# A change to a kernel

A Trainium2 kernel in raw Bass. Each change is traced through the code before it is run; then its result is given, and at the end why.

## The inputs

From the reference program:

~~~python
D_MODEL = 1024
BATCH = 1
SEQ = 256
DEPTH = 2
CHUNK = 64
HEAD_DIM = 64
N_Q_HEADS = D_MODEL // HEAD_DIM
GQA_GROUP = 8
N_KV_HEADS = N_Q_HEADS // GQA_GROUP
WINDOW = 128
WIN_CHUNKS = WINDOW // CHUNK
ROPE_THETA = 10000.0
CONV_CHANNELS = D_MODEL
CONV_WIDTH = 31
D_FF = 2816
FFN_CONV_WIDTH = 3
EPS = 1e-5
NEG_INF = -1e30
ATTN_W = N_Q_HEADS * HEAD_DIM
KV_W = N_KV_HEADS * HEAD_DIM
IN_PROJ = ATTN_W + 2 * KV_W + 2 * CONV_CHANNELS + 2 * D_MODEL
SPLITS = (ATTN_W, ATTN_W + KV_W, ATTN_W + 2 * KV_W, ATTN_W + 2 * KV_W + 2 * CONV_CHANNELS)
kernel_name = 'hybrid_swa_sink_conformer_conv_convffn'
_drawn_inputs = setup_inputs
def setup_inputs(seed: int = 0) -> dict:
    key = jax.random.key(seed)
    ks = jax.random.split(key, 20)
    f32 = jnp.float32
    def nrm(k, shape, scale):
        return jax.random.normal(k, shape, f32) * scale
    x = jax.random.normal(ks[0], (BATCH, SEQ, D_MODEL), f32)
    stream_offset = jax.random.randint(ks[1], (BATCH,), 0, 64, dtype=jnp.int32) * CHUNK
    positions = stream_offset[:, None] + jnp.arange(SEQ, dtype=jnp.int32)[None, :]
    return {
        'x': x,
        'positions': positions,
        'attn_norm_g': 1.0 + nrm(ks[2], (DEPTH, D_MODEL), 0.02),
        'w_in': nrm(ks[3], (DEPTH, D_MODEL, IN_PROJ), D_MODEL ** -0.5),
        'attn_sinks': nrm(ks[4], (DEPTH, N_Q_HEADS), 0.5),
        'w_attn_o': nrm(ks[5], (DEPTH, ATTN_W, D_MODEL), ATTN_W ** -0.5),
        'conv_dw_w': nrm(ks[6], (DEPTH, CONV_WIDTH, CONV_CHANNELS), CONV_WIDTH ** -0.5),
        'conv_dw_b': nrm(ks[7], (DEPTH, CONV_CHANNELS), 0.02),
        'conv_ln_g': 1.0 + nrm(ks[8], (DEPTH, CONV_CHANNELS), 0.02),
        'conv_ln_b': nrm(ks[9], (DEPTH, CONV_CHANNELS), 0.02),
        'w_conv_o': nrm(ks[10], (DEPTH, CONV_CHANNELS, D_MODEL), CONV_CHANNELS ** -0.5),
        'w_out': nrm(ks[11], (DEPTH, D_MODEL, D_MODEL), D_MODEL ** -0.5),
        'ffn_norm_g': 1.0 + nrm(ks[12], (DEPTH, D_MODEL), 0.02),
        'w_ffn_up': nrm(ks[13], (DEPTH, D_MODEL, 2 * D_FF), D_MODEL ** -0.5),
        'ffn_dw_w': nrm(ks[14], (DEPTH, FFN_CONV_WIDTH, 2 * D_FF), FFN_CONV_WIDTH ** -0.5),
        'ffn_dw_b': nrm(ks[15], (DEPTH, 2 * D_FF), 0.02),
        'w_ffn_down': nrm(ks[16], (DEPTH, D_FF, D_MODEL), D_FF ** -0.5),
        'final_norm_g': 1.0 + nrm(ks[17], (D_MODEL,), 0.02),
    }
def setup_inputs(seed=0):
    import zlib
    import numpy as np
    out = dict(_drawn_inputs(seed))
    spreads = {}
    factors = {'attn_norm_g': 4.548,
     'attn_sinks': 8.0,
     'conv_dw_b': 2.673,
     'conv_ln_g': 4.945,
     'conv_ln_b': 5.633,
     'ffn_norm_g': 2.891,
     'ffn_dw_b': 2.8,
     'final_norm_g': 2.871}
    for name, (base, spread) in spreads.items():
        noise = np.random.default_rng([zlib.crc32(name.encode()), seed]).standard_normal(out[name].shape)
        drawn = base * np.exp(spread * noise) if base else spread * noise
        out[name] = __import__('jax').numpy.asarray(drawn.astype(out[name].dtype))
    for name, factor in factors.items():
        out[name] = (out[name] * factor).astype(out[name].dtype)
    return out
~~~

## The kernel

This version passes the check below. Parts that the changes do not touch are left out, as marked.

~~~python
import concourse.bass as bass
from concourse import mybir
from contextlib import ExitStack
DEPTH, D_MODEL, SEQ = 2, 1024, 256
CHUNK, HEAD_DIM, N_HEADS, N_KV = 64, 64, 16, 2
CONV_WIDTH, D_FF = 31, 2816
THETA, EPS = 10000.0, 1e-5
P = 128
NT = D_MODEL // P
T = SEQ
FT = D_FF // P
N_CHUNKS = SEQ // CHUNK
# ... lines 13 to 17 left out
RING = 3
U_GLU, U_KV, U_Q, U_GATE = 0, 8, 9, 13
U_AO, U_CO, U_OUT, U_FFN = 21, 25, 29, 33
FFN_STEPS = FT // 2
UNITS = U_FFN + 3 * FFN_STEPS
# ... lines 23 to 28 left out
USES = UNITS // RING
PA_G, PA_CB, PA_LG, PA_LB, PA_FG = 0, 8, 16, 24, 32
# ... lines 31 to 33 left out
NPAR = PA_FW + 2 * FT * 4
# ... lines 35 to 58 left out
def hybrid_encoder(nc, x_in, pos_in, const_in, par_in, gf_in, w_in, y_out):
# ... lines 60 to 62 left out
    with ctx:
# ... lines 64 to 67 left out
        def sem(name):
            return ctx.enter_context(nc.semaphore(name))
# ... lines 70 to 73 left out
        hh, hl = sb("hh", [P, NT, T], f32r), sb("hl", [P, NT, T], f32r)
        oh, ol = sb("oh", [P, NT, T], f32r), sb("ol", [P, NT, T], f32r)
        uh, ul = sb("uh", [P, NT, T], f32r), sb("ul", [P, NT, T], f32r)
        fh, fl = oh[:, 0:4, :], ol[:, 0:4, :]
        const = sb("const", [P, NCONST])
        ones = sb("ones", [P, P])
# ... lines 80 to 88 left out
        sq = qk[:, 0:2048].rearrange("p (n t) -> p n t", n=NT)
        h32 = qk[:, 2048:4096].rearrange("p (n t) -> p n t", n=NT)
# ... lines 91 to 104 left out
        up = gate[:, 0, 0:4, :].rearrange("p (a n) t -> p a n t", a=2)
        pos_i, turns = probs[0][:, 0:2, :].bitcast(i32), probsT[0][:, 2:4, :]
        ang, aabs = sb("ang", [P, 2, P])[:, :, :], sb("aabs", [P, 2, P])[:, :, :]
        pu = [pb(f"pu{s}") for s in range(RING)]
        ps = [pb(f"ps{i}") for i in range(2)]
# ... lines 110 to 115 stand in the diff
        hi_ready = [sem(f"hi_ready{s}") for s in range(RING)]
        lo_ready = [sem(f"lo_ready{s}") for s in range(RING)]
        unit_done = [sem(f"unit_done{s}") for s in range(RING)]
# ... lines 119 to 124 stand in the diff
        quarters_done, quarters_kept = sem("quarters_done"), sem("quarters_kept")
        y_gained, y_first = sem("y_gained"), sem("y_first")
        sq_ready, stat_done, ln_done, rstd_ready = sem("sq_ready"), sem("stat_done"), sem("ln_done"), sem("rstd_ready")
        h32_ready, hh_ready, hl_ready, x_ready = sem("h32_ready"), sem("hh_ready"), sem("hl_ready"), sem("x_ready")
        glu_tanh, u_ready, conv_step = sem("glu_tanh"), sem("u_ready"), sem("conv_step")
        tap_products, products_added, pool_conv = sem("tap_products"), sem("products_added"), sem("pool_conv")
        kv_raw, rot_done, rope_ab, rope_done = sem("kv_raw"), sem("rot_done"), sem("rope_ab"), sem("rope_done")
        vt_done, v_ready = sem("vt_done"), sem("v_ready")
        s_done, mx_step, exp_done, den_step, p_ready = sem("s_done"), sem("mx_step"), sem("exp_done"), sem("den_step"), sem("p_ready")
        tr_done, pt_ready, pv_done, oh_ready, ol_ready = sem("tr_done"), sem("pt_ready"), sem("pv_done"), sem("oh_ready"), sem("ol_ready")
        xc_ready, t_ready, silu_ready, uh_ready, ul_ready = sem("xc_ready"), sem("t_ready"), sem("silu_ready"), sem("uh_ready"), sem("ul_ready")
        gate_ready, m_step = sem("gate_ready"), sem("m_step")
        down_zero, down_done, up_ready, f_conv0, f_tap, f_silu, f_ready, fh_ready, fl_ready = [
            sem(n) for n in ("down_zero", "down_done", "up_ready", "f_conv0", "f_tap", "f_silu", "f_ready", "fh_ready", "fl_ready")]
        y_ready, y_out_s = sem("y_ready"), sem("y_out")
        def uses(l, u):
            return l * USES + u // RING
        def boundary_quarters(l):
            return po[:, 1, :] if l < DEPTH - 1 else pu[0][:, 0, :]
# ... lines 144 to 149 left out
        def result_read(l, u):
            if u < U_KV:
                return u_ready, l * NT + u + 1
            if u < U_GATE:
                return rope_ab, l * 10 + 2 * (u - U_KV) + 1
            if u < U_AO:
                return gate_ready, l * NT + u - U_GATE + 1
            if u < U_CO:
# ... lines 158 to 164 stand in the diff
            def load_unit(s, at):
                sp.dma_start(raw[s][:, :], w_in[at, :, :].rearrange("a p n -> p (a n)")).then_inc(raw_in[s], 16)
            def load_piece(s, p):
                at = slice(p * PIECE, (p + 1) * PIECE)
                sp.dma_start(raw[s][:, at], w_in[s:s + 1, :, at].rearrange("a p n -> p (a n)")).then_inc(piece_in[s][p], 16)
# ... lines 170 to 179 left out
            for r in range(1, DEPTH * USES):
# ... lines 181 to 185 left out
            for p in (1, 3):
                sp.wait_ge(y_ready, p)
                sp.dma_start(y_out[:, 2 * p:2 * p + 2, :], h32[:, 2 * p:2 * p + 2, :]).then_inc(y_out_s, 16)
            sp.wait_ge(y_out_s, 16 * (NT // 2))
        @block.gpsimd
        def _(pool):
            nc.gpsimd.memset(ones[:, :], 1.0 / D_MODEL).then_inc(setup, 1)
            nc.gpsimd.memset(quarter[:, :], 1.0 / QUARTER).then_inc(setup, 1)
            nc.gpsimd.memset(upad[:, :, 0:CONV_WIDTH - 1], 0.0).then_inc(pad_zero, 1)
            def split_low(s, n):
                pool.wait_ge(hi_ready[s], hi_count(n))
                nc.gpsimd.tensor_tensor(wlo[s][:, :], raw[s][:, :], whi[s][:, :].bitcast(f32), ALU.subtract).then_inc(lo_ready[s], 1)
            def add_products(l, n):
# ... lines 199 to 201 left out
                nc.gpsimd.tensor_tensor(two_sums, two_sums, products[n % PRODUCT_BUFFERS], ALU.add).then_inc(products_added, 1)
            def end_products(l):
                n = PRODUCTS - 2
                pool.wait_ge(products_added, l * ADDITIONS + n)
                nc.gpsimd.tensor_tensor(two_sums[:, 0, :], two_sums[:, 0, :], two_sums[:, 1, :], ALU.add).then_inc(products_added, 1)
                pool.wait_ge(tap_products, l * PRODUCTS + n + 2)
                pool.wait_ge(products_added, l * ADDITIONS + n + 1)
                nc.gpsimd.tensor_tensor(cv[:, POOL_TILE, :], two_sums[:, 0, :], products[n % PRODUCT_BUFFERS][:, 0, :], ALU.add).then_inc(pool_conv, 1)
            for s in range(RING):
                for p in range(POOL_PIECES[s]):
                    at = slice(p * PIECE, (p + 1) * PIECE)
                    pool.wait_ge(hi_ready[s], p + 1)
                    nc.gpsimd.tensor_tensor(wlo[s][:, at], raw[s][:, at], whi[s][:, at].bitcast(f32), ALU.subtract).then_inc(lo_ready[s], 1)
            for l in range(DEPTH):
                for r in range(1, U_FFN // RING):
                    for s in range(RING):
                        split_low(s, l * USES + r)
                        if r * RING + s in PRODUCT_UNITS:
# ... lines 220 to 226 stand in the diff
                        split_low(s, l * USES + USES)
            pool.wait_ge(y_gained, 1)
            pool.wait_ge(rstd_ready, DEPTH * 3 + 1)
            nc.gpsimd.tensor_tensor(h32[:, 0:2, :], h32[:, 0:2, :], rstd[:, :].unsqueeze(1).to_broadcast([P, 2, T]), ALU.mult).then_inc(y_first, 1)
        @block.scalar
        def _(act):
            A = nc.scalar.activation
            act.dma_start(const[:, 0:NEARLY], const_in[:, 0:NEARLY]).then_inc(c_in, 16)
            def split_high(l, s, n):
                act.wait_ge(raw_in[s], (l * USES + n) * 16)
                act.wait_ge(unit_done[s], l * USES + n)
                A(whi[s][:, :], raw[s][:, :], ACT.Copy).then_inc(hi_ready[s], 1)
# ... lines 239 to 264 left out
            def high_piece(s, p):
                at = slice(p * PIECE, (p + 1) * PIECE)
                act.wait_ge(piece_in[s][p], 16)
                A(whi[s][:, at], raw[s][:, at], ACT.Copy).then_inc(hi_ready[s], 1)
            def load_roots():
                act.preload_act_table_set("natural_log_exp_and_others")
            def inverse_root(bank, stats, roots, out):
                act.wait_ge(stat_done, stats)
                A(lnv[:, :], bank, ACT.Ln, bias=const[:, C_EPS:C_EPS + 1]).then_inc(ln_done, 1)
                act.wait_ge(ln_done, roots)
                A(out, lnv[:, :], ACT.Exp, scale=-0.5).then_inc(rstd_ready, 1)
            def keep_quarters(bank, n):
                act.wait_ge(quarters_done, n)
                A(lnv[:, :], bank, ACT.Copy).then_inc(quarters_kept, 1)
            def gained_high(l, p, src):
                for t in (2 * p, 2 * p + 1):
                    gain = const[:, C_GAIN + l * NT + t:C_GAIN + l * NT + t + 1]
                    last = A(uh[:, t, :], src[:, t % 2, :], ACT.Copy, scale=gain)
                last.then_inc(uh_ready, 1)
            def high_pair(high, ready, before, p, src):
                act.wait_ge(h32_ready, before + 2 * p + 2)
                A(high[:, 2 * p:2 * p + 2, :], src, ACT.Copy).then_inc(ready, 1)
            def square(p):
                A(sq[:, 2 * p:2 * p + 2, :], x[:, 2 * p:2 * p + 2, :], ACT.Square).then_inc(sq_ready, 1)
# ... lines 289 to 300 left out
            inverse_root(po[:, 0, :], 1, 1, rstd[:, :])
            for p in range(NT // 2):
                if p + 2 < PIECES:
                    high_piece(1, p + 2)
                high_pair(hh, hh_ready, 0, p, down[p][:, :, :])
            for p in range(PIECES):
                high_piece(2, p)
            act.dma_start(par_all[:, NPAR:2 * NPAR], par_in[:, NPAR:2 * NPAR]).then_inc(par_in_s[1], 16)
            act.dma_start(gf[:, :], gf_in).then_inc(gf_in_s, 16)
            for l in range(DEPTH):
# ... lines 311 to 317 stand in the diff
                        next_high(l, u)
                        act.wait_ge(glu_scaled, l + 1)
                    else:
                        act.wait_ge(unit_done[u % RING], finished(l, u))
                    if i >= 2:
                        act.wait_ge(u_ready, l * NT + i - 1)
                    A(kvraw[:, i % 2, :], pu[u % RING][:, 1, :], ACT.Tanh, scale=0.5).then_inc(glu_tanh, 1)
                    if i == 0:
                        act.wait_ge(par_in_s[l], 16)
                        taps = par[:, PA_CW:PA_CW + NT * CONV_WIDTH]
                        A(taps, taps, ACT.Copy, scale=0.5).then_inc(par_ready, 1)
                    if i == NT - 1 and l == 0:
                        act.wait_ge(table, TABLE_STEPS)
                        A(sin[:, :], po[:, 1, :], ACT.Sin).then_inc(act_table, 1)
                        A(aabs, po[:, 1, :], ACT.Abs).then_inc(abs_ready, 1)
                        act.wait_ge(abs_ready, 1)
                        A(cos[:, :], aabs, ACT.Sin, scale=-1.0, bias=const[:, C_HALFPI:C_HALFPI + 1]).then_inc(act_table, 1)
                    if i > 0:
                        next_high(l, u)
                    if i == 2:
                        for pairs in (top, less_top):
                            for g in range(N_KV):
                                sinks = par[:, PA_SINK + GROUP_PAIRS * g:PA_SINK + GROUP_PAIRS * (g + 1)]
                                both = sinks.unsqueeze(1).to_broadcast([P, N_CHUNKS // 2, GROUP_PAIRS])
                                even, swapped = [pairs[:, N_CHUNKS * g + parity:N_CHUNKS * (g + 1):2, :, 1] for parity in range(2)]
                                A(even, both, ACT.Copy)
                                A(swapped[0:64], both[64:128], ACT.Copy)
                                A(swapped[64:128], both[0:64], ACT.Copy).then_inc(par_ready, 1)
                def swap_halves(n, src, tiles, scale):
                    if n:
                        act.wait_ge(rope_done, l * 10 + 2 * n)
                    for block in range(4):
                        rows, other = slice(32 * block, 32 * block + 32), slice(32 * (block ^ 1), 32 * (block ^ 1) + 32)
                        last = A(pt[rows, 0:tiles, :], src[other], ACT.Copy, scale=scale if block % 2 else -scale)
# ... lines 352 to 356 left out
                A(kvraw[:, 1, :], pu[u % RING][:, 1, :], ACT.Copy).then_inc(kv_raw, 1)
                next_high(l, u)
                for i in range(4):
# ... lines 360 to 362 left out
                    if i == 1:
                        act.wait_ge(vt_done, l + 1)
                        A(vwin[0:CHUNK, 0, :], po[0:CHUNK, 0, 0:P], ACT.Copy).then_inc(v_ready, 1)
                        A(vwin[:, 1:N_CHUNKS, :], po[:, :, :].rearrange("p a (b t) -> p (a b) t", t=P)[:, 1:N_CHUNKS, :], ACT.Copy).then_inc(v_ready, 1)
                    next_high(l, u)
                def evict_transposed(n):
                    act.wait_ge(tr_done, l * GROUPS + n + 1)
                    A(probsT[n % 2][:, :, :], pt[:, :, :].rearrange("p a (b t) -> p (a b) t", t=P), ACT.Copy).then_inc(pt_ready, 1)
                def high_of_o(n):
                    c, g = n % N_CHUNKS, n // N_CHUNKS
                    act.wait_ge(pv_done, l * GROUPS + n + 1)
                    A(oh[:, 4 * g:4 * g + 4, CHUNK * c:CHUNK * c + CHUNK], outputs, ACT.Copy).then_inc(oh_ready, 1)
                def exps(n):
# ... lines 376 to 378 left out
                    scores = ps[n % 2][:, :, :].rearrange("p a (b t) -> p (a b) t", t=P)
                    A(mass[:, n, :, 0], mass[:, n, :, 0], ACT.Exp)
                    for j in range(GROUP_PAIRS):
                        last = A(probs[n % 2][:, j, 0:keys], scores[:, j, 0:keys], ACT.Exp,
                                 bias=less_top[:, n, j, 0:1], accum_out=mass[:, n, j, 1:2])
                    last.then_inc(exp_done, 1)
                def probabilities(n):
                    keys = CHUNK if n % N_CHUNKS == 0 else P
                    act.wait_ge(den_step, (l * GROUPS + n) * 2 + 2)
                    for j in range(GROUP_PAIRS):
                        pr = probs[n % 2][:, j, 0:keys]
                        last = A(pr, pr, ACT.Copy, scale=share[:, n, j:j + 1])
                    last.then_inc(p_ready, 1)
                for i in range(NT):
# ... lines 393 to 400 left out
                        act.wait_ge(rope_done, l * 10 + 10)
                    act.wait_ge(unit_done[u % RING], finished(l, u))
                    A(gate[:, :, i, :], pu[u % RING][:, :, :], ACT.Tanh, scale=0.5).then_inc(gate_ready, 1)
                    next_high(l, u)
# ... lines 405 to 417 stand in the diff
                    act.wait_ge(t_ready, l * 4 + p + 1)
                    if p >= 2:
                        act.wait_ge(ul_ready, l * 12 + 4 + p - 1)
                    for t in (2 * p, 2 * p + 1):
                        last = A(swish[p % 2][:, t % 2, :], cv[:, t, :], ACT.Silu, scale=par[:, PA_LG + t:PA_LG + t + 1],
                                 bias=par[:, PA_LB + t:PA_LB + t + 1])
# ... lines 424 to 426 left out
                next_high(l, U_AO + 3)
                for i in range(4):
                    act.wait_ge(m_step, l * 12 + 4 + 2 * i + 2)
                    A(hh[:, 2 * i:2 * i + 2, :], pu[(U_CO + i) % RING][:, :, :], ACT.Copy, scale=0.5).then_inc(hh_ready, 1)
# ... lines 431 to 440 stand in the diff
                    act.wait_ge(up_ready, k + 1)
                    if before is not None:
                        act.wait_ge(f_ready, before)
                    for half, col in ((0, gcol), (1, vcol)):
                        A(fbuf[:, ab, half, :], up[:, ab, half, :], ACT.Identity, scale=par[:, col + 2:col + 2 + 1],
                          bias=par[:, col + 3:col + 3 + 1]).then_inc(f_conv0, 1)
# ... lines 447 to 449 left out
                    A(fbuf[:, ab, 2, :], fbuf[:, ab, 0, :], ACT.Silu).then_inc(f_silu, 1)
                def hidden_high(k, ab, parity):
                    act.wait_ge(f_ready, k + 1)
                    A(fh[:, 2 * parity + ab, :], fbuf[:, ab, 3, :], ACT.Copy).then_inc(fh_ready, 1)
                base = l * FT
                hidden_tile(base, 0, PA_FW, PA_FW + FT * 4, None, lambda: next_high(l, U_FFN))
                hidden_high(base, 0, 0)
                hidden_tile(base + 1, 1, PA_FW + 4, PA_FW + FT * 4 + 4, None, lambda: next_high(l, U_FFN + 1))
                hidden_high(base + 1, 1, 0)
                def ffn_step(j, parity, last):
# ... lines 460 to 462 left out
                    act.wait_ge(unit_done[1], l * USES + j + 11)
# ... lines 464 to 474 left out
                if l < DEPTH - 1:
                    for s in range(AHEAD):
                        split_high(l, s, USES)
                for i in range(4):
                    act.wait_ge(x_ready, l * 8 + 4 + i + 1)
                    A(sq[:, 2 * i:2 * i + 2, :], down[i][:, :, :], ACT.Square).then_inc(sq_ready, 1)
                    if l < DEPTH - 1:
                        gained_high(l + 1, i, down[i][:, :, :])
                    elif i == 0:
                        act.wait_ge(gf_in_s, 16)
# ... lines 485 to 491 stand in the diff
            act.wait_ge(y_first, 1)
            act.dma_start(y_out[:, 0:2, :], h32[:, 0:2, :]).then_inc(y_out_s, 16)
            act.wait_ge(y_ready, 2)
            act.dma_start(y_out[:, 4:6, :], h32[:, 4:6, :]).then_inc(y_out_s, 16)
        @block.vector
        def _(dve):
# ... lines 498 to 504 left out
            def angle_turns(scale, turns):
                step(V.tensor_scalar(turns, ang, 1.0 / sum(pi_parts(scale)), ROUNDING, ALU.mult, ALU.add))
                step(V.tensor_scalar(turns, turns, -ROUNDING, None, ALU.add))
            def angle_rest(scale, turns):
                for part in pi_parts(scale):
                    step(V.scalar_tensor_tensor(ang, turns, -part, ang, ALU.mult, ALU.add))
            def gained_low(l, p):
                dve.wait_ge(uh_ready, l * 12 + p + 1)
                for t in (2 * p, 2 * p + 1):
                    gain = const[:, C_GAIN + l * NT + t:C_GAIN + l * NT + t + 1]
                    last = V.scalar_tensor_tensor(ul[:, t, :], down[p][:, t % 2, :], gain, uh[:, t, :].bitcast(f32),
                                                  ALU.mult, ALU.subtract)
                last.then_inc(ul_ready, 1)
            def normalise(l):
                dve.wait_ge(rstd_ready, l * 3 + 1)
                def low(p):
                    dve.wait_ge(hh_ready, l * 8 + p + 1)
                    V.tensor_tensor(hl[:, 2 * p:2 * p + 2, :], down[p][:, :, :],
                                    hh[:, 2 * p:2 * p + 2, :].bitcast(f32), ALU.subtract).then_inc(hl_ready, 1)
                for p in range(NT // 2):
                    if l > 0:
                        dve.wait_ge(x_kept, (l - 1) * 4 + p + 1)
                    for t in (2 * p, 2 * p + 1):
                        gain = const[:, C_GAIN + l * NT + t:C_GAIN + l * NT + t + 1]
                        V.scalar_tensor_tensor(down[p][:, t % 2, :], down[p][:, t % 2, :], gain, rstd[:, :],
                                               ALU.mult, ALU.mult).then_inc(h32_ready, 1)
# ... lines 531 to 534 left out
            for p in range(NT // 2):
                dve.wait_ge(x_in_s[p], 16)
                V.tensor_copy(down[p][:, :, :], x[:, 2 * p:2 * p + 2, :]).then_inc(copied, 1)
# ... lines 538 to 543 left out
            for l in range(DEPTH):
                par = par_all[:, l * NPAR:(l + 1) * NPAR]
                normalise(l)
                if l == 0:
                    angle_rest(ANGLE_SCALES[0], pu[2][:, 0, :])
                    for p in range(POOL_PIECES[2], PIECES):
                        at = slice(p * PIECE, (p + 1) * PIECE)
                        dve.wait_ge(hi_ready[2], p + 1)
                        V.tensor_tensor(wlo[2][:, at], raw[2][:, at], whi[2][:, at].bitcast(f32), ALU.subtract).then_inc(late_low, 1)
                dve.wait_ge(unit_done[U_GLU % RING], finished(l, U_GLU))
                V.tensor_tensor(pu[U_GLU % RING][:, :, :], pu[U_GLU % RING][:, :, :],
                                rstd[:, :].unsqueeze(1).to_broadcast([P, 2, T]), ALU.mult).then_inc(glu_scaled, 1)
                dve.wait_ge(pad_zero, 1)
                def glu(i):
                    u = U_GLU + i
                    dve.wait_ge(glu_tanh, l * NT + i + 1)
                    V.scalar_tensor_tensor(upad[:, i, CONV_WIDTH - 1:], kvraw[:, i % 2, :], 1.0, pu[u % RING][:, 0, :],
                                           ALU.add, ALU.mult).then_inc(u_ready, 1)
                def conv(first, last):
                    for n in range(first, last):
                        pair = n // TAPS
                        for j in range(2):
# ... lines 566 to 570 left out
                            if k == TAPS:
                                dve.wait_ge(conv_step, l * 2 * CONV_STEPS + 2 * n + j)
                                V.tensor_tensor(cv[:, t, :], pc[:, 0, :], cv[:, t, :], ALU.add).then_inc(conv_step, 1)
# ... lines 574 to 580 left out
                            if begins and k == 0:
                                V.tensor_scalar(sums, upad[:, t, 0:T], w, par[:, PA_CB + t:PA_CB + t + 1], ALU.mult, ALU.add).then_inc(conv_step, 1)
                            elif begins:
                                V.tensor_scalar(sums, upad[:, t, k:k + T], w, None, ALU.mult).then_inc(conv_step, 1)
                            else:
                                out = cv[:, t, :] if ends else sums
                                V.scalar_tensor_tensor(out, upad[:, t, k:k + T], w, sums, ALU.mult, ALU.add).then_inc(conv_step, 1)
# ... lines 588 to 600 left out
                def rotate(n, src, tiles, scale, outs):
# ... lines 602 to 607 left out
                    V.scalar_tensor_tensor(a, src, scale, c, ALU.mult, ALU.mult).then_inc(rope_ab, 1)
                    V.tensor_tensor(b, b, s, ALU.mult).then_inc(rope_ab, 1)
                    dve.wait_ge(rope_ab, l * 10 + 2 * n + 2)
                    for rows, out in outs:
                        last = V.tensor_tensor(out, a[rows], b[rows], ALU.add)
# ... lines 613 to 621 left out
                def maxima(n):
# ... lines 623 to 630 left out
                    V.tensor_reduce(mass[:, n, :, 0], less_top[:, n, :, :], AX.X, ALU.add).then_inc(mx_step, 1)
                def denominators(n):
# ... lines 633 to 635 left out
                    V.tensor_reduce(whole[:, n, :], mass[:, n, :, :], AX.X, ALU.add).then_inc(den_step, 1)
# ... lines 637 to 640 left out
                def low_of_o(n):
# ... lines 642 to 644 left out
                    V.tensor_tensor(ol[at], outputs, oh[at].bitcast(f32), ALU.subtract).then_inc(ol_ready, 1)
# ... lines 646 to 658 left out
                def merge_attention(i):
# ... lines 660 to 663 left out
                    V.scalar_tensor_tensor(g0, g0, 1.0, pu[u % RING][:, :, :], ALU.add, ALU.mult).then_inc(m_step, 1)
                assert step_now == CONV_STEPS
                dve.wait_ge(stat_done, l * 4 + 2)
                for p in range(NT // 2):
                    c2 = cv[:, 2 * p:2 * p + 2, :]
                    V.tensor_tensor(c2, c2, ps[0][:, 0, :].unsqueeze(1).to_broadcast([P, 2, T]), ALU.subtract).then_inc(xc_ready, 1)
# ... lines 670 to 672 left out
                for p in range(NT // 2):
                    c2 = cv[:, 2 * p:2 * p + 2, :]
                    dve.wait_ge(xc_ready, l * 4 + p + 1)
                    V.tensor_tensor(c2, c2, ps[1][:, 1, :].unsqueeze(1).to_broadcast([P, 2, T]), ALU.mult).then_inc(t_ready, 1)
                for p in range(NT // 2):
                    dve.wait_ge(silu_ready, l * 4 + p + 1)
                    V.tensor_copy(uh[:, 2 * p:2 * p + 2, :], swish[p % 2][:, :, :]).then_inc(uh_ready, 1)
                    dve.wait_ge(uh_ready, l * 12 + 4 + p + 1)
                    V.tensor_tensor(ul[:, 2 * p:2 * p + 2, :], swish[p % 2][:, :, :], uh[:, 2 * p:2 * p + 2, :].bitcast(f32),
                                    ALU.subtract).then_inc(ul_ready, 1)
# ... lines 683 to 685 left out
                dve.wait_ge(ul_ready, l * 12 + 8)
                for bank in down:
                    last = V.memset(bank[:, :, :], 0.0)
                last.then_inc(down_zero, 1)
                for i in range(4):
# ... lines 691 to 693 left out
                    y = pu[u % RING][:, :, :]
                    V.scalar_tensor_tensor(y, gate[:, 1, 2 * i:2 * i + 2, :], 1.0, y, ALU.add, ALU.mult).then_inc(m_step, 1)
                    dve.wait_ge(m_step, l * 12 + 4 + 2 * i + 1)
                    V.tensor_tensor(y, y, gate[:, 0, 2 * i:2 * i + 2, :], ALU.add).then_inc(m_step, 1)
                    dve.wait_ge(hh_ready, l * 8 + 4 + i + 1)
                    V.scalar_tensor_tensor(hl[:, 2 * i:2 * i + 2, :], y, 0.5, hh[:, 2 * i:2 * i + 2, :].bitcast(f32),
                                           ALU.mult, ALU.subtract).then_inc(hl_ready, 1)
# ... lines 701 to 721 stand in the diff
                    V.tensor_tensor(up[:, ab, :, :], pu[s][:, :, :], rstd[:, :].unsqueeze(1).to_broadcast([P, 2, T]),
                                    ALU.mult).then_inc(up_ready, 1)
                def hidden_tile(k, ab, gcol, vcol):
                    for m in range(4):
# ... lines 726 to 733 left out
                        last = V.scalar_tensor_tensor(acc, up[:, ab, half, 0:T - shift], par[:, col:col + 1], acc,
                                                      ALU.mult, ALU.add).then_inc(f_tap, 1)
                    dve.wait_ge(f_tap, k * 4 + 4)
                    dve.wait_ge(f_silu, k + 1)
                    V.scalar_tensor_tensor(fbuf[:, ab, 3, :], fbuf[:, ab, 2, :], 1.0, fbuf[:, ab, 1, :], ALU.mult, ALU.mult).then_inc(f_ready, 1)
                def hidden_low(k, ab, parity):
                    dve.wait_ge(fh_ready, k + 1)
                    V.scalar_tensor_tensor(fl[:, 2 * parity + ab, :], fbuf[:, ab, 3, :], 1.0, fh[:, 2 * parity + ab, :].bitcast(f32),
# ... lines 742 to 753 stand in the diff
                    scale_up(2, 0, l * USES + j + 11)
                    hidden_low(k - 1, 1, 1 - parity)
                    hidden_tile(k, 0, col, col + FT * 4)
                    split_low(2, j + 11)
                    scale_up(0, 1, l * USES + j + 12)
                    hidden_low(k, 0, parity)
                    hidden_tile(k + 1, 1, col + 4, col + FT * 4 + 4)
                    if not last:
                        split_low(0, j + 12)
# ... lines 763 to 768 left out
                def gain_output(p):
                    dve.wait_ge(gf_in_s, 16)
                    dve.wait_ge(sq_ready, l * 12 + 12 + p + 1)
                    for t in (2 * p, 2 * p + 1):
                        V.tensor_scalar(down[p][:, t % 2, :], down[p][:, t % 2, :], gf[:, t:t + 1], None, ALU.mult).then_inc(y_gained, 1)
                for i in range(4):
                    if i < 3:
# ... lines 776 to 781 stand in the diff
                    elif i >= 2:
                        gain_output(i - 1)
                if l < DEPTH - 1:
                    gained_low(l + 1, 3)
                    for i in range(4):
                        V.tensor_copy(x[:, 2 * i:2 * i + 2, :], down[i][:, :, :]).then_inc(x_kept, 1)
# ... lines 788 to 790 left out
            for p in range(1, NT // 2):
                V.tensor_tensor(h32[:, 2 * p:2 * p + 2, :], down[p][:, :, :], rstd[:, :].unsqueeze(1).to_broadcast([P, 2, T]), ALU.mult).then_inc(y_ready, 1)
        @block.tensor
        def _(pe):
            MM = nc.tensor.matmul
            def product(out, s, block, hi, lo, start, stop, accumulate=False):
                w = slice(block * P, block * P + P)
                MM(out, whi[s][:, w], hi, start=start, stop=False, skip_group_check=accumulate)
                MM(out, whi[s][:, w], lo, start=False, stop=False, skip_group_check=accumulate)
                return MM(out, wlo[s][:, w], hi, start=False, stop=stop, skip_group_check=accumulate)
            def unit(s, uses_before, hi, lo, ready=None, between={}):
                pe.wait_ge(hi_ready[s], hi_count(uses_before))
                pe.wait_ge(lo_ready[s], lo_count(s, uses_before))
                for m in range(2):
                    for k in range(NT):
# ... lines 806 to 809 left out
                        last = product(pu[s][:, m, :], s, 2 * k + m, hi[:, k, :], lo[:, k, :], k == 0, k == NT - 1)
                last.then_inc(unit_done[s], 1)
            def sum_pair(bank, src, p, first, sem, value):
                pe.wait_ge(sem, value)
                for t in (2 * p, 2 * p + 1):
                    last = MM(bank, ones[:, :], src[:, t, :], start=first and t == 2 * p, stop=(t == NT - 1), skip_group_check=True)
                if p == NT // 2 - 1:
                    last.then_inc(stat_done, 1)
            def sum_quarters(bank, src, tiles, last_tiles, sem, value):
                pe.wait_ge(sem, value)
                for t in tiles:
                    rows = slice(QUARTER * (t % 4), QUARTER * (t % 4) + QUARTER)
                    last = MM(bank[rows, :], quarter[:, :], src[:, t, :], start=(t < 4), stop=True, skip_group_check=True)
                if last_tiles:
                    last.then_inc(quarters_done, 1)
            def add_quarters(bank, n, first, last):
                pe.wait_ge(quarters_kept, n)
                total = MM(bank, ones[:, :], lnv[:, :], start=first, stop=last, skip_group_check=True)
                if last:
                    total.then_inc(stat_done, 1)
# ... lines 830 to 843 left out
            for l in range(DEPTH):
                def standard(u, hi, lo, ready=None, between={}):
                    if u >= RING:
                        pe.wait_ge(*result_read(l, u - RING))
                    unit(u % RING, uses(l, u), hi, lo, ready, between)
                def in_pairs(u, hi, lo, ready):
                    s, n = u % RING, uses(l, u)
                    pe.wait_ge(*result_read(l, u - RING))
                    pe.wait_ge(hi_ready[s], hi_count(n))
                    pe.wait_ge(lo_ready[s], lo_count(s, n))
                    paired_unit(s, hi, lo, ready, {})
# ... lines 855 to 883 left out
                def values(n):
# ... lines 885 to 889 left out
                    for odd in range(2):
                        rows, queries = slice(64 * odd, 64 * odd + 64), slice(CHUNK * (odd ^ (n % 2)), CHUNK * (odd ^ (n % 2)) + CHUNK)
                        last = MM(outputs[rows, :, :], vwin[:, c, HEAD_DIM * g:HEAD_DIM * g + HEAD_DIM],
# ... lines 893 to 896 left out
                def squared(n):
                    return sq_ready, l * 12 + n
                h_ready = parts_ready(hh_ready, l * 8, hl_ready, l * 8)
                def first_parts(p):
                    if l == 0:
                        piece_ready(U_GLU, p)
                    elif p == 0:
                        pe.wait_ge(hi_ready[U_GLU], hi_count(l * USES))
                        pe.wait_ge(lo_ready[U_GLU], lo_count(U_GLU, l * USES))
                    pe.wait_ge(uh_ready, l * 12 + p + 1)
                    pe.wait_ge(ul_ready, l * 12 + p + 1)
                def second_parts(p):
                    if l == 0:
                        piece_ready(U_GLU + 1, p)
                    elif p == 0:
                        pe.wait_ge(hi_ready[U_GLU + 1], hi_count(l * USES))
                        pe.wait_ge(lo_ready[U_GLU + 1], lo_count(U_GLU + 1, l * USES))
# ... lines 914 to 920 left out
                def first_sum():
                    sum_pair(po[:, 0, :], sq, 0, True, *squared(1))
                def first_rest():
                    for p in range(1, NT // 2):
                        sum_pair(po[:, 0, :], sq, p, False, *squared(p + 1))
# ... lines 926 to 932 stand in the diff
                for i in range(2, NT):
                    if l == 0 and i == 2:
                        pe.wait_ge(table, 7)
                        paired_unit(U_GLU + i, hh, hl, lambda p: piece_ready(U_GLU + 2, p), {})
                    else:
                        standard(U_GLU + i, hh, hl)
                if l == 0:
                    pe.wait_ge(matrices_in, 16)
                standard(U_KV, hh, hl)
                standard(U_Q, hh, hl)
                pe.wait_ge(kv_raw, l + 1)
                windows = po[:, :, :].rearrange("p a (b t) -> p (a b) t", t=P)
# ... lines 945 to 947 left out
                for i in range(4):
                    if i < 3:
                        standard(U_Q + 1 + i, hh, hl)
                    else:
                        scores(0)
                        standard(U_GATE, hh, hl)
                def group_half(i, group):
# ... lines 955 to 964 left out
                    for m in range(2):
                        for k in range(GROUP_PAIRS * group, GROUP_PAIRS * (group + 1)):
                            last = product(pu[s][:, m, :], s, 2 * k + m, oh[:, k, :], ol[:, k, :],
# ... lines 968 to 970 left out
                for i in range(GROUPS):
                    if i + 1 < GROUPS:
                        standard(U_GATE + i + 1, hh, hl, None, {(1, 0): lambda: scores(i + 1)} if i % 2 else {})
# ... lines 974 to 978 left out
                group_half(1, 0)
                values(GROUPS - 1)
                pe.wait_ge(exp_done, l * GROUPS + GROUPS - 1)
                pe.wait_ge(pool_conv, l + 1)
# ... lines 983 to 996 stand in the diff
                for i in range(1, 4):
                    standard(U_CO + i, uh, ul)
                merged = parts_ready(hh_ready, l * 8 + 4, hl_ready, l * 8 + 4)
                for i in range(4):
                    if i == 0:
# ... lines 1002 to 1012 stand in the diff
                    for ab in range(2):
                        pe.wait_ge(fh_ready, k + ab + 1)
                        pe.wait_ge(fl_ready, k + ab + 1)
                        tile = 2 * parity + ab
                        for m in range(NT):
                            last = product(down[m // 2][:, m % 2, :], s, NT * ab + m, fh[:, tile, :], fl[:, tile, :], False, True, True)
                    last.then_inc(unit_done[s], 1)
                def ffn_step(j, parity):
                    k = j * 2 + l * FT
                    n = l * USES + j
                    pe.wait_ge(up_ready, k - 1)
                    unit(2, n + 10, uh, ul)
                    pe.wait_ge(up_ready, k)
                    unit(0, n + 11, uh, ul)
# ... lines 1027 to 1032 left out
                pe.wait_ge(hi_ready[2], hi_count((l + 1) * USES - 1))
                pe.wait_ge(lo_ready[2], lo_count(2, (l + 1) * USES - 1))
                pe.wait_ge(fh_ready, (l + 1) * FT)
                pe.wait_ge(fl_ready, (l + 1) * FT)
                for i in range(4):
                    for m in (2 * i, 2 * i + 1):
                        for ab in range(2):
                            last = product(down[i][:, m % 2, :], 2, NT * ab + m, fh[:, ab, :], fl[:, ab, :], False, True, True)
                    if i < 3:
                        last.then_inc(down_done, 1)
                    else:
                        last.then_inc(unit_done[2], 1)
# ... lines 1045 to 1051 stand in the diff
    import concourse.bacc as bacc
    from concourse.bass_utils import run_bass_kernel_spmd
    a = {n: np.ascontiguousarray(v) for n, v in inputs.items()}
    def columns(v):
        v = v.reshape(v.shape[:-1] + (v.shape[-1] // P, P))
# ... lines 1057 to 1059 left out
    for l in range(DEPTH):
        p = np.empty((P, NPAR), np.float32)
        for at, name in ((PA_G, "attn_norm_g"), (PA_CB, "conv_dw_b"), (PA_LG, "conv_ln_g"), (PA_LB, "conv_ln_b"), (PA_FG, "ffn_norm_g")):
# ... lines 1063 to 1078 left out
        down = a["w_ffn_down"][l].reshape(FFN_STEPS, 2, P, D_MODEL)
        order += ups[0:2]
        for j in range(1, FFN_STEPS):
            order += [ups[2 * j], ups[2 * j + 1], down[j - 1]]
        order += [down[FFN_STEPS - 1]]
# ... lines 1084 to 1111 left out
~~~

## The check

Each version is built for the chip and then run in the instruction-level simulator with its race detector on. The run must end, and the outputs must be finite and agree with the reference within bounds. A version can fail by a data race, a semaphore race, a deadlock, NaN or inf, wrong values, a read of memory that it has not written, or a refusal by the build. The simulator fills memory that was never written with NaN and refuses most reads of bytes that still belong to an earlier tile.

## Change 1, to the kernel above

~~~diff
--- before.py
+++ after.py
@@ -110,6 +110,7 @@
         pt, po, pc = pb("pt"), pb("po"), pb("pc")
         down = [ps[0], ps[1], pt, pc]
         swish = [pt, pc]
+        fold = [h32[:, n, :] for n in range(2)]
         outputs = po[:, 0, :].rearrange("p (b t) -> p b t", b=GROUP_PAIRS)
         raw_in = [sem(f"raw_in{s}") for s in range(RING)]
         piece_in = [[sem(f"piece_in{s}_{p}") for p in range(PIECES)] for s in range(RING)]
@@ -119,6 +120,7 @@
         x_in_s = [sem(f"x_in{p}") for p in range(NT // 2)]
         c_in, matrices_in, pos_s, gf_in_s = sem("const_in"), sem("matrices_in"), sem("pos_in"), sem("gf_in")
         par_in_s = [sem(f"par_in{l}") for l in range(DEPTH)]
+        x_copied, folded = sem("x_copied"), sem("folded")
         copied, x_kept, glu_scaled, late_low, abs_ready = sem("copied"), sem("x_kept"), sem("glu_scaled"), sem("late_low"), sem("abs_ready")
         setup, table, act_table = sem("setup"), sem("table"), sem("act_table")
         par_ready, pad_zero = sem("par_ready"), sem("pad_zero")
@@ -158,7 +160,7 @@
                 return m_step, l * 12 + u - U_AO + 1
             if u < U_OUT:
                 return hl_ready, l * 8 + 4 + u - U_CO + 1
-            return x_ready, l * 8 + u - U_OUT + 1
+            return x_copied, l * 4 + u - U_OUT + 1
         block = ctx.enter_context(nc.Block())
         @block.sync
         def _(sp):
@@ -220,7 +222,9 @@
                             add_products(l, PRODUCT_UNITS.index(r * RING + s))
                         if r * RING + s == PRODUCT_UNITS[-1]:
                             end_products(l)
-                for n in range(12, USES):
+                for s in range(RING):
+                    split_low(s, l * USES + 11)
+                for n in range(13, USES):
                     split_low(1, l * USES + n)
                 if l < DEPTH - 1:
                     for s in range(RING):
@@ -311,7 +315,7 @@
                 par = par_all[:, l * NPAR:(l + 1) * NPAR]
                 if l > 0:
                     for p in range(NT // 2):
-                        high_pair(hh, hh_ready, l * 2 * NT, p, down[p][:, :, :])
+                        high_pair(hh, hh_ready, l * NT, p, down[p][:, :, :])
                 for i in range(NT):
                     u = U_GLU + i
                     if i == 0:
@@ -405,13 +409,13 @@
                 evict_transposed(GROUPS - 1)
                 high_of_o(GROUPS - 2)
                 high_of_o(GROUPS - 1)
-                keep_quarters(ps[0][:, 1, :], l * 4 + 1)
+                keep_quarters(ps[0][:, 1, :], l * 3 + 1)
                 next_high(l, U_AO)
                 for p in range(NT // 2):
                     act.wait_ge(xc_ready, l * 4 + p + 1)
                     A(sq[:, 2 * p:2 * p + 2, :], cv[:, 2 * p:2 * p + 2, :], ACT.Square).then_inc(sq_ready, 1)
                 next_high(l, U_AO + 1)
-                keep_quarters(ps[1][:, 1, :], l * 4 + 2)
+                keep_quarters(ps[1][:, 1, :], l * 3 + 2)
                 load_roots()
                 inverse_root(ps[1][:, 0, :], l * 4 + 3, l * 3 + 2, ps[1][:, 1, :])
                 for p in range(NT // 2):
@@ -431,10 +435,12 @@
                     next_high(l, U_CO + i)
                 for i in range(4):
                     act.wait_ge(x_ready, l * 8 + i + 1)
-                    A(sq[:, 2 * i:2 * i + 2, :], x[:, 2 * i:2 * i + 2, :], ACT.Square).then_inc(sq_ready, 1)
-                    high_pair(uh, uh_ready, l * 2 * NT + NT, i, h32[:, 2 * i:2 * i + 2, :])
+                    y = pu[(U_OUT + i) % RING]
+                    A(po[:, :, :] if i == 0 else sq[:, 2 * i:2 * i + 2, :], y[:, :, :], ACT.Square).then_inc(sq_ready, 1)
+                    for t in (2 * i, 2 * i + 1):
+                        last = A(uh[:, t, :], y[:, t % 2, :], ACT.Copy, scale=par[:, PA_FG + t:PA_FG + t + 1])
+                    last.then_inc(uh_ready, 1)
                     next_high(l, U_OUT + i)
-                keep_quarters(po[:, 1, :], l * 4 + 3)
                 load_roots()
                 inverse_root(po[:, 0, :], l * 4 + 4, l * 3 + 3, rstd[:, :])
                 def hidden_tile(k, ab, gcol, vcol, before=None, split=None):
@@ -485,7 +491,7 @@
                         for t in range(2):
                             last = A(h32[:, t, :], down[0][:, t, :], ACT.Copy, scale=gf[:, t:t + 1])
                         last.then_inc(y_gained, 1)
-                keep_quarters(boundary_quarters(l), l * 4 + 4)
+                keep_quarters(boundary_quarters(l), l * 3 + 3)
                 if l < DEPTH - 1:
                     split_high(l, 2, USES)
                 inverse_root(po[:, 0, :], l * 4 + 5, l * 3 + 4, rstd[:, :])
@@ -701,21 +707,38 @@
                 def split_low(s, n):
                     dve.wait_ge(hi_ready[s], hi_count(l * USES + n))
                     V.tensor_tensor(wlo[s][:, :], raw[s][:, :], whi[s][:, :].bitcast(f32), ALU.subtract).then_inc(lo_ready[s], 1)
-                def input_low(p):
-                    dve.wait_ge(uh_ready, l * 12 + 8 + p + 1)
-                    V.tensor_tensor(ul[:, 2 * p:2 * p + 2, :], h32[:, 2 * p:2 * p + 2, :],
-                                    uh[:, 2 * p:2 * p + 2, :].bitcast(f32), ALU.subtract).then_inc(ul_ready, 1)
+                def input_low(i):
+                    y = pu[(U_OUT + i) % RING]
+                    dve.wait_ge(uh_ready, l * 12 + 8 + i + 1)
+                    for t in (2 * i, 2 * i + 1):
+                        last = V.scalar_tensor_tensor(ul[:, t, :], y[:, t % 2, :], par[:, PA_FG + t:PA_FG + t + 1],
+                                                      uh[:, t, :].bitcast(f32), ALU.mult, ALU.subtract)
+                    last.then_inc(ul_ready, 1)
+                def add_squares(i):
+                    dve.wait_ge(sq_ready, l * 12 + 8 + i + 1)
+                    if i > 1:
+                        dve.wait_ge(folded, l * 5 + i - 1)
+                    V.tensor_tensor(po[:, :, :], sq[:, 2 * i:2 * i + 2, :], po[:, :, :], ALU.add).then_inc(folded, 1)
+                def fold_last():
+                    dve.wait_ge(sq_ready, l * 12 + 12)
+                    dve.wait_ge(folded, l * 5 + 2)
+                    V.tensor_tensor(fold[0], sq[:, 7, :], po[:, 1, :], ALU.add).then_inc(folded, 1)
+                    V.tensor_tensor(po[:, 0, :], sq[:, 6, :], po[:, 0, :], ALU.add).then_inc(folded, 1)
                 for i in range(4):
                     u = U_OUT + i
                     dve.wait_ge(unit_done[u % RING], finished(l, u))
                     x2 = x[:, 2 * i:2 * i + 2, :]
-                    V.tensor_tensor(x2, pu[u % RING][:, :, :], x2, ALU.add).then_inc(x_ready, 1)
+                    V.tensor_tensor(pu[u % RING][:, :, :], pu[u % RING][:, :, :], x2, ALU.add).then_inc(x_ready, 1)
+                    if i >= 2:
+                        add_squares(i - 1)
+                    if i == 3:
+                        fold_last()
+                    input_low(i)
+                    if i == 3:
+                        dve.wait_ge(folded, l * 5 + 4)
+                        V.tensor_tensor(fold[1], fold[0], po[:, 0, :], ALU.add).then_inc(folded, 1)
                     dve.wait_ge(x_ready, l * 8 + i + 1)
-                    for t in (2 * i, 2 * i + 1):
-                        V.tensor_scalar(h32[:, t, :], x[:, t, :], par[:, PA_FG + t:PA_FG + t + 1], None, ALU.mult).then_inc(h32_ready, 1)
-                    input_low(i)
-                    if i >= 2:
-                        split_low(i - 2, 11)
+                    V.tensor_copy(x2, pu[u % RING][:, :, :]).then_inc(x_copied, 1)
                 dve.wait_ge(rstd_ready, l * 3 + 3)
                 def scale_up(s, ab, done_value):
                     dve.wait_ge(unit_done[s], done_value)
@@ -742,12 +765,12 @@
                                            ALU.mult, ALU.subtract).then_inc(fl_ready, 1)
                 k0 = l * FT
                 scale_up(0, 0, finished(l, U_FFN))
-                split_low(2, 11)
                 hidden_tile(k0, 0, PA_FW, PA_FW + FT * 4)
                 split_low(0, 12)
                 scale_up(1, 1, finished(l, U_FFN + 1))
                 hidden_low(k0, 0, 0)
                 hidden_tile(k0 + 1, 1, PA_FW + 4, PA_FW + FT * 4 + 4)
+                split_low(1, 12)
                 def ffn_step(j, parity, last):
                     k = j * 2 + l * FT
                     col = j * 8 + PA_FW
@@ -776,6 +799,8 @@
                         dve.wait_ge(down_done, l * 3 + i + 1)
                     else:
                         dve.wait_ge(unit_done[2], l * USES + USES)
+                    if i == 0:
+                        dve.wait_ge(x_copied, l * 4 + 4)
                     V.tensor_tensor(down[i][:, :, :], down[i][:, :, :], x[:, 2 * i:2 * i + 2, :], ALU.add).then_inc(x_ready, 1)
                     if l < DEPTH - 1 and i:
                         gained_low(l + 1, i - 1)
@@ -926,7 +951,7 @@
                 def quarters_of_third():
                     sum_quarters(boundary_quarters(l - 1), sq, range(4, 6), True, *squared(3))
                 def rest_of_sum():
-                    add_quarters(po[:, 0, :], l * 4, True, False)
+                    add_quarters(po[:, 0, :], l * 3, True, False)
                     sum_pair(po[:, 0, :], sq, 3, False, *squared(4))
                 paired_unit(U_GLU, uh, ul, first_parts, {0: first_sum, 1: first_rest} if l == 0 else {0: quarters_of_third, 1: rest_of_sum})
                 paired_unit(U_GLU + 1, hh, hl, second_parts, {})
@@ -983,14 +1008,14 @@
                 sum_quarters(ps[0][:, 1, :], cv, range(0, 4), False, *convolved(1))
                 sum_quarters(ps[0][:, 1, :], cv, range(4, 8), True, *convolved(3))
                 group_half(0, 1)
-                add_quarters(ps[0][:, 0, :], l * 4 + 1, True, True)
+                add_quarters(ps[0][:, 0, :], l * 3 + 1, True, True)
                 group_half(1, 1)
                 def sum_variance():
                     sum_quarters(ps[1][:, 1, :], sq, range(0, 4), False, *squared(6))
                     sum_quarters(ps[1][:, 1, :], sq, range(4, 8), True, *squared(8))
                 standard(U_AO + 2, oh, ol, None, {
                     (0, 4): sum_variance,
-                    (1, 2): lambda: add_quarters(ps[1][:, 0, :], l * 4 + 2, True, True)})
+                    (1, 2): lambda: add_quarters(ps[1][:, 0, :], l * 3 + 2, True, True)})
                 standard(U_AO + 3, oh, ol)
                 u_parts = parts_ready(uh_ready, l * 12 + 4, ul_ready, l * 12 + 4)
                 in_pairs(U_CO, uh, ul, u_parts)
@@ -1002,11 +1027,10 @@
                         in_pairs(U_OUT, hh, hl, merged)
                     else:
                         standard(U_OUT + i, hh, hl)
-                sum_quarters(po[:, 1, :], sq, range(0, 4), False, *squared(10))
                 scaled = parts_ready(uh_ready, l * 12 + 8, ul_ready, l * 12 + 8)
-                standard(U_FFN, uh, ul, scaled, {
-                    (1, 0): lambda: sum_quarters(po[:, 1, :], sq, range(4, 8), True, *squared(12)),
-                    (1, 6): lambda: add_quarters(po[:, 0, :], l * 4 + 3, True, True)})
+                in_pairs(U_FFN, uh, ul, scaled)
+                pe.wait_ge(folded, l * 5 + 5)
+                MM(po[:, 0, :], ones[:, :], fold[1], start=True, stop=True, skip_group_check=True).then_inc(stat_done, 1)
                 pe.wait_ge(down_zero, l + 1)
                 standard(U_FFN + 1, uh, ul)
                 def down_unit(s, k, parity):
@@ -1045,7 +1069,7 @@
                 sum_quarters(boundary_quarters(l), sq, range(0, 4), l == DEPTH - 1, *squared(14))
                 if l == DEPTH - 1:
                     sum_pair(po[:, 0, :], sq, 2, True, *squared(15))
-                    add_quarters(po[:, 0, :], l * 4 + 4, False, False)
+                    add_quarters(po[:, 0, :], l * 3 + 3, False, False)
                     sum_pair(po[:, 0, :], sq, 3, False, *squared(16))
 def kernel(**inputs):
     import numpy as np
~~~

### Trace

1. Hunks in order.
 - 110/119: `fold` = h32 tiles 0 and 1 (qk columns from 2048); new semaphores `x_copied`, `folded`.
 - 158: `result_read` for u ≥ U_OUT becomes `x_copied, l * 4 + ...`.
 - 220: Pool takes split 11 on three slots, slot 1 from 13.
 - 311: `h32_ready` base becomes l*NT.
 - 405, 485, 926, 983, 1045: quarters counters go from 4 to 3 per layer.
 - 431: ACT squares and gains read `pu`; the first square goes to `po`.
 - 701: DVE adds x into `pu`, folds squares, copies x back. 742: DVE takes `split_low(1, 12)`. 776: wait on x_copied.
 - 1002: PE uses `in_pairs` for U_FFN and one `ones` matmul on fold[1].

2. Quarters counters. Per layer, quarters_done now comes from the ps[0], ps[1] and boundary sums: 3. Keeps wait l*3+1, +2, +3. PE waits l*3+1 and l*3+2, then (l+1)*3 at the next layer's `rest_of_sum`, and l*3+3 in the last layer. For l=1: 4, 5, 6. These agree.
 stat_done: the removed add_quarters incremented once with last=True, and the new MM also does `.then_inc(stat_done, 1)`. The stat_done waits l*4+2..5 still fit.

3. h32_ready. The removed DVE multiplies gave 8 increments per layer; `normalise` gives 8 and remains. For l=1, `high_pair` waits 8+2p+2, from 10 to 16, which the second normalise reaches. The old uh waiter is removed with its increments. Any waits in the left-out lines 531 to 534 cannot be read.

4. Which bank does each unit take? U_OUT=29: pu2; 30: pu0; 31: pu1; 32: pu2; U_FFN=33: pu0; 34: pu1. Unit 32 waits result_read(29) = x_copied l*4+1; 33 waits x_copied +2; 34 waits +3. Each matches the copy that last reads that bank.
 Unit 35 writes pu2 with only `pe.wait_ge(up_ready, k - 1)`, which is l*FT+1 at j=1. Its previous reader is the copy for i=3. That copy precedes `scale_up(0, 0, ...)` on DVE, a strict FIFO queue, and the later instruction carries the increment. Does a later increment cover an earlier DVE instruction? PE also waits on `ready` of U_FFN, but those waits do not cover the copy. The kernel relies on this same cover wherever a two-trip loop puts only `last.then_inc(ul_ready, 1)`; the Trainium skill on the Vector engine also says the next operation does not start until the pipe empties, save where no hold applies. Besides, the first PE write needs scale_up's end, its own semaphore and a matmul fill. The read is judged ordered.

5. Can ACT and DVE meet in one PSUM bank? The Trainium skill on PSUM makes even two reads of a bank by two engines a collision. Trip i: DVE adds into pu and increments x_ready; ACT squares y, then two Copies, the second incrementing uh_ready. `input_low(i)` waits `uh_ready, l * 12 + 8 + i + 1`, so DVE reads y after ACT's last read. The copy follows on DVE. In between, for i=2 and 3, DVE works on po, sq and h32 only. ACT's next read of pu needs x_ready of i+1. PE writes pu0 in U_FFN while DVE is in pu1 or pu2. No pair overlaps.

6. po. At i=0 ACT writes all of po. Its earlier contents are `outputs` and, in po[:, 1, :], the value windows, read by ACT itself and by DVE's low_of_o; ACT waits x_ready of i=0, a later DVE instruction gated on unit_done of U_OUT. `add_squares(1)` at i=2 waits sq_ready l*12+10, after the po square (+9) on the same ACT queue. `add_squares(2)` at i=3 waits sq_ready +11 and folded l*5+1. `fold_last` waits sq_ready +12 and folded +2, raising 3 and 4. The final add waits folded +4 and raises 5. Five per layer, so l=1 starts at 5. ACT touches po next only after stat_done; PE writes po after folded l*5+5. Closed.

7. Is the sum right? po halves hold tiles 0/1, plus 2/3, plus 4/5; sq 7 joins po[:,1], sq 6 joins po[:,0], and both join in fold[1]. All eight tiles enter once. `ones` is 1/D_MODEL, so po[:,0] is the mean square on every partition. fp32 by fp32, as with lnv.

8. Deadlock at i=3: fold_last waits for ACT's square i=3, which needs only x_ready l*8+4, already issued by DVE. ACT before it runs `next_high(l, U_OUT + 2)`, needing unit_done and raw loads (its body is left out). PE's U_FFN waits x_copied +2 and parts as uh/ul arrive; DVE never needs U_FFN before the loop ends. No cycle.

9. lo_ready. Slot 1: Pool 11, DVE 12, Pool 13 to 21. Slots 0 and 2: Pool 11, then DVE `split_low(0, 12)`, `split_low(2, j + 11)` from 12 on? At j=1 that is split_low(2, 12), and at j=10 it is 21. Slot 0: j+12 up to 21 at j=9. All uses 11 to 21 are covered once. Could Pool's 13 meet a wait meant for DVE's 12? split_high for 13 waits `unit_done[s], l * USES + n`, so unit 12 finished first and had waited lo 12. The two engines' increments are ordered.
 DVE's `split_low(1, 12)` needs hi for unit 37, issued by `next_high(l, U_FFN + 1)` inside ACT's hidden_tile, if next_high serves u+3 (its body is left out). That tile completes before DVE passes f_silu. No wait circles back.

10. x and fold lifetimes. The copy writes x after the add that read it, with x_ready waited. The down add reads x after `x_copied, l * 4 + 4`. fold lies in qk; Pool's additions to `two_sums` there finished before unit_done of U_OUT. The next writer of qk follows rstd, which follows the MM. sq tiles 0 and 1 lose a writer here and no printed line reads them before the down squares.

11. Operand legality: each new DVE instruction has at most one PSUM input (y with uh, sq with po, fold[0] with po, pu with x). ACT scale is a [P, 1] slice of par, loaded under par_in_s. The values y*g and y*g − uh match the old split. `in_pairs` serves U_OUT already, unit_done included.

12. Weighing: no fault was found. The riskiest new access is DVE reading y in the bank ACT reads, closed by `dve.wait_ge(uh_ready, l * 12 + 8 + i + 1)`; next is unit 35 overwriting pu2, closed by DVE order before up_ready. The remaining doubt lies in left-out lines. The forecast is that the version passes.

Verdict before the run: it passes the check (chance of passing: 85 in 100).

### Result

The version passed the check. It also gave the right result on a Trainium2 chip.

## Why change 1 passed

A near version deadlocked:

~~~text
DeadlockException: Deadlock detected!
simulate(): machine quiescent with 25 timeline(s) still parked — deadlock:
  core 0 I-1411: parked on SemWait { wait: SyncWait { sync_type: semaphore, id: 154, ant_name: Some("h32_ready"), wait_mode: sem_ge_imm, wait_value: Some(18), wait_reg: None }, receive_overhead_ns: 8 }
  core 0 I-211: parked on SemWait { wait: SyncWait { sync_type: semaphore, id: 118, ant_name: Some("lo_ready0"), wait_mode: sem_ge_imm, wait_value: Some(27), wait_reg: None }, receive_overhead_ns: 0 }
[cut]
~~~

From that version to this one:

~~~diff
--- before.py
+++ after.py
@@ -316,5 +316,5 @@
                 if l > 0:
                     for p in range(NT // 2):
-                        high_pair(hh, hh_ready, l * 2 * NT, p, down[p][:, :, :])
+                        high_pair(hh, hh_ready, l * NT, p, down[p][:, :, :])
                 for i in range(NT):
                     u = U_GLU + i
~~~

The place where the near version broke is the base of `h32_ready`. Change 1 deletes the DVE loop whose `V.tensor_scalar(h32[:, t, :], ...)` ended in `.then_inc(h32_ready, 1)`. That loop ran 4 × 2 = 8 times per layer. What remains printed is `normalise`, 8 increments per layer, so the count is 8 after layer 0 and 16 after layer 1's `normalise`.

In `high_pair`, ACT waits `before + 2 * p + 2`. With `high_pair(hh, hh_ready, l * NT, p, ...)` and l = 1, the waits are 10, 12, 14 and 16, and all are reached.

The near version kept `l * 2 * NT`, so its first wait at l = 1 is 16 + 0 + 2 = 18. Its message shows `h32_ready` parked on `Some(18)`, a value above the 16 that the printed increments can raise. The two versions differ only in that line. The `lo_ready0` wait of 27 in the same message is likely downstream of the stuck ACT; the message does not name the link.

The rule comes from the code: a wait's constant must not exceed the increments left. The bank reuse also holds: `input_low` waits for `uh_ready` before DVE reads the bank ACT reads, which the Trainium skill on PSUM requires. The chip run gave the right result for the passing version; no chip run of the near version is shown.

The trace in hindsight. Step 3 closed the risk the near version exposes: it recounted 8 increments per layer and waits "from 10 to 16". Step 12 ranked the shared `pu` bank as riskiest and did not name `h32_ready`, though step 3 had settled it.

Steps 8 and 9 rested on the left-out body of `next_high`, and step 10 on unprinted readers and writers of `qk`. Step 4 rested on DVE order covering the i = 3 copy before `up_ready`. The pass agrees with those readings, and the chip result agrees for its own run. Left-out lines near `normalise` were flagged in step 3, and the pass agrees with them adding no missing count.

To carry over. When a change removes a block that increments a semaphore, recount the increments per layer that remain and recompute every wait whose base multiplies by the layer index, at the second layer as well as the first.
